# Transformer block: mLSTM and differential attention branches, then product-key expert layer

A Trainium2 kernel in Tile, and a series of changes to it. Each change is traced through the code, then its result is given.

Weights stream from DRAM through `take()`, and each piece is split into a rounded F32R part and its remainder, so that three matmuls per product in `PASS` stand for one fp32 product. The modulated token chunks sit in `hL` and `hC`, and the projection blocks read them while generators queued in `front`, `back` and `side` are advanced by `pump`. Those generators carry the convolution, rope, attention, mLSTM and retrieval work. In the expert layer `u_pair` computes the inputs of Gelu for two expert rows at a time. The gates, and the activations of all but the last four rows, go to `ag_dram`, and lists of used experts gather the value rows that are accumulated in `out_acc`. Tile inserts all semaphores, and pools with a fixed number of slots per tag order the reuse of buffers.

## The inputs

The reference program's inputs, by name, type and shape:

~~~text
x: float32 [1, 256, 2048]
c: float32 [1, 2048]
ctx: float32 [1, 256, 2048]
c_ctx: float32 [2048]
w_mod: float32 [1, 2048, 12288]
b_mod: float32 [1, 12288]
norm1_w: float32 [1, 2048]
w_in: float32 [1, 2048, 11296]
b_in: float32 [1, 11296]
conv_w: float32 [1, 5, 2048]
conv_b: float32 [1, 2048]
m_norm_w: float32 [1, 8, 128]
lambdas: float32 [1, 4, 64]
a_norm_w: float32 [1, 128]
w_pa: float32 [1, 1024, 2048]
w_pb: float32 [1, 1024, 2048]
w_out: float32 [1, 2048, 2048]
norm2_w: float32 [1, 2048]
w_pq: float32 [1, 2048, 2048]
sub_keys: float32 [1, 8, 2, 128, 128]
expert_u: float32 [1, 16384, 2048]
expert_v: float32 [1, 16384, 2048]
final_norm_w: float32 [2048]
~~~

## The kernel

This version passes the check below. Parts that the changes do not touch are left out, as marked.

~~~python
import math
from contextlib import ExitStack
import numpy as np
import concourse.bass as bass
import concourse.tile as tile
from concourse import mybir
import concourse._compat as _compat
def _quiet(msg, *args, **kwargs):
    pass
_compat.warn_once_per_call_stack = _quiet
_compat.log.warn_once_per_call_stack = _quiet
F32 = mybir.dt.float32
F32R = mybir.dt.float32r
F16 = mybir.dt.float16
I32 = mybir.dt.int32
U32 = mybir.dt.uint32
AF = mybir.ActivationFunctionType
OP = mybir.AluOpType
AX = mybir.AxisListType
PSUM = bass.MemoryType.PSUM
DRAM = bass.MemoryType.DRAM
P = 128
D = 2048
T = 256
KT = D // P
HEADS = 8
EPS = 1e-6
LAM_INIT = 0.8 - 0.6 * math.exp(-0.3 * 0)
M_SCALE = 128 ** -0.5
A_SCALE = 64 ** -0.5
NEG = -3.4028235e38
OFF = {"qm": 0, "km": 1024, "vm": 2048, "zm": 3072, "gm": 4096, "qa": 4128, "ka": 5152,
       "va": 6176, "ga": 7200, "gb": 9248}
COLS = {"qm": 1024, "km": 1024, "vm": 1024, "zm": 1024, "qa": 1024, "ka": 1024, "va": 1024,
        "ga": 2048, "gb": 2048}
BLOCKS = [(n, b) for n in ("vm", "km", "va", "ka", "qa", "qm", "zm", "ga", "gb")
          for b in range(COLS[n] // 512)]
N_LIST = P - 4
CAPS = (31, 33, 33)
BASE = (0, 31, 64)
N_BLOCKS = 97
NOWHERE = N_BLOCKS * P
N_EXPERTS = P * P
LIST_ORDER = [b for i in range(33) for b in ([(0, i)] if i < 31 else []) + [(1, i), (2, i)]]
def build(tc, a, dump=None):
    nc = tc.nc
    mm = nc.tensor.matmul
    dump = dump or {}
    def show(name, t, *i):
        if name in dump:
            nc.sync.dma_start(dump[name][i] if i else dump[name], t)
    cst = tc.alloc_tile_pool(name="cst", bufs=1)
    dr = tc.alloc_tile_pool(name="dr", bufs=1, space=DRAM)
    def col(shape, name, src=None, dt=F32):
        t = cst.tile(shape, dt, name=name)
        if src is not None:
            nc.gpsimd.dma_start(t, src)
        return t
    def load(src, pool, bufs, queue=nc.sync):
        r = pool.tile([P, 1024], F32, name="raw", tag="raw", bufs=bufs)
        queue.dma_start(r, src)
        return r
    rings = []
    def stage(src, ring=None):
        if ring is None:
            ring = rings.pop(0)
            rings.append(ring)
        pool, bufs = ring
        r = load(src, pool, bufs[0])
        h = pool.tile([P, 1024], F32R, name="hi", tag="hi", bufs=bufs[1])
        nc.scalar.copy(h, r)
        l = pool.tile([P, 1024], F32R, name="lo", tag="lo", bufs=bufs[2])
        nc.vector.tensor_tensor(l, r, h.bitcast(F32), op=OP.subtract)
        return h, l
    def pieces():
        for i in range(len(BLOCKS)):
            for kp in range(8):
                yield a["w_in"][i, kp]
        for blk in range(4):
            for kp in range(8):
                yield a["w_pb" if kp < 4 else "w_pa"][blk, kp % 4]
        for n in ("w_out", "w_pq"):
            for i in range(32):
                yield a[n][i // 8, i % 8]
        for i in range(2 * P):
            yield a["expert_u"][i // 2, i % 2]
        for i in range(N_LIST, P):
            for hf_ in range(2):
                yield a["expert_v"][i * P:(i + 1) * P, hf_ * 1024:(hf_ + 1) * 1024]
    ahead = []
    todo = pieces()
    look = [1]
    def take():
        while len(ahead) < look[0]:
            src = next(todo, None)
            ahead.append(None if src is None else stage(src))
        return ahead.pop(0)
    def row_to_all(dst, src, n):
        nc.gpsimd.dma_start(dst, bass.AP(tensor=src.tensor, offset=src.offset, ap=[[0, P], [1, n]]))
    def b3(t, n):
        return t.unsqueeze(2).to_broadcast([P, t.shape[1], n])
    ctc = col([P, 2, KT], "ctc")
    nc.sync.dma_start(ctc, a["c_cols"])
    ident = col([P, P], "ident")
    nc.sync.dma_start(ident, a["ident"])
    b1c = col([P, 2, KT], "b1c", a["bmod_cols"])
    nwc = col([P, 2, KT], "nwc", a["norm_cols"])
    sel4 = col([4, 2], "sel4", a["sel4"])
    ones = col([P, P], "ones")
    nc.vector.memset(ones, 1.0)
    mhalf = col([P, 16], "mhalf")
    nc.vector.memset(mhalf, -0.5)
    sf = col([P, KT, 2], "sf")
    mod2 = col([P, 2, KT], "mod2")
    iota = col([P, P], "iota")
    bic = col([P, 64], "bic")
    g_dram = dr.tile([2, KT, P], F32, name="g_dram")
    s_dram = dr.tile([1, D], F32, name="s_dram")
    m_dram = dr.tile([40, T], F32, name="m_dram")
    x1_dram = dr.tile([T, D], F32, name="x1_dram")
    ag_dram = [dr.tile([N_EXPERTS + P, 2 * P], F32, name=f"ag{t}_dram") for t in range(2)]
    over_dram = dr.tile([P, N_LIST], F32, name="over_dram")
    def rstd(pool, ss, n, w, name):
        v = pool.tile([P, w], F32, name=name + "v", bufs=1)
        nc.vector.tensor_scalar(v, ss, 1.0 / n, EPS, op0=OP.mult, op1=OP.add)
        r = pool.tile([P, w], F32, name=name, bufs=1)
        nc.gpsimd.tensor_tensor(r, v, mhalf[:, :w], op=OP.pow)
        return r
    psA = tc.alloc_tile_pool(name="psA", bufs=4, space=PSUM)
    psM = tc.alloc_tile_pool(name="psM", bufs=4, space=PSUM)
    def acc_tile():
        return psA.tile([P, 512], F32, name="acc", tag="acc")
    def m_tile():
        return psM.tile([P, 512], F32, name="m", tag="m")
    gco = tc.alloc_tile_pool(name="gco", bufs=1, side="right")
    acol = gco.tile([P, 2, 40], F32, name="acol")
    ecol = gco.tile([P, 2, 40], F32, name="ecol")
    wcol = gco.tile([P, 2, 40], F32, name="wcol")
    mcol = gco.tile([P, 40], F32, name="mcol")
    mrow = gco.tile([40, T], F32, name="mrow")
    def brow_tile(row, blk):
        b = gco.tile([P, 512], F32, name="brow", tag="brow", bufs=2)
        row_to_all(b, a["b_in_rows"][row, blk * 512:(blk + 1) * 512], 512)
        return b
    hlp = tc.alloc_tile_pool(name="hlp", bufs=1, side="right")
    hcp = tc.alloc_tile_pool(name="hcp", bufs=1, side="right")
    hL = [[hlp.tile([P, 4, T], F32R, name=f"hL{s}{j}") for j in range(4)] for s in range(2)]
    hC = [[hcp.tile([P, 4, T], F32R, name=f"hC{s}{j}") for j in range(4)] for s in range(2)]
    def hT(s, c, k, tok=None):
        t = (hC if c else hL)[s][k // 4][:, k % 4]
        return t if tok is None else t[:, tok * P:(tok + 1) * P]
    PASS = ((0, 0), (0, 1), (1, 0))
    ALL = (0, 1, 2, 3)
# ... lines 154 to 157 left out
    def step(q):
        while q:
            try:
                next(q[0])
                return
            except StopIteration:
                q.pop(0)
    def pump(rate, ahead=2, beside=0):
        for i, (q, r) in enumerate(((front, ahead), (back, rate), (side, beside))):
            credit[i] += r if q else 0
            while credit[i] > 0.99:
                credit[i] -= 1
                step(q)
# ... lines 171 to 179 left out
    def drain():
        while front or back:
            step(front)
            step(back)
    def token_part(acc, hl, kp, lhs, first, last):
        for ti in range(len(acc)):
            for k2 in range(2):
                for i, (sa, sb) in enumerate(PASS):
                    mm(acc[ti], lhsT=lhs(sa, ti, 2 * kp + k2), rhs=hl[sb][:, k2 * 512:(k2 + 1) * 512],
                       start=first and k2 == 0 and i == 0, stop=last and k2 == 1 and i == 2)
    def chan_part(acc, hl, kp, rhs, n, first, last):
        for c in range(4):
            for k2 in range(2):
                k = 2 * kp + k2
                for i, (sa, sb) in enumerate(PASS):
                    for g in range(n):
                        w = (c if n == 1 else g) % 2
                        mm(acc[c][:, g * T:(g + 1) * T],
                           lhsT=hl[sb][:, k2 * 512 + c * P:k2 * 512 + (c + 1) * P], rhs=rhs(sa, g, k),
                           start=first and k2 == 0 and i == 0 and w == 0,
                           stop=last and k2 == 1 and i == 2 and w == 1, skip_group_check=True)
    def h_lhs(s, t, k):
        return hT(s, t // 2, k, t % 2)
    def finish(done, acc):
        g = done(acc)
        if g is not None:
            next(g)
            front.append(g)
    def token_block(lhs, n, done, *rate):
        acc = [acc_tile() for _ in range(n)]
        for kp in range(8):
            token_part(acc, take(), kp, lhs, kp == 0, kp == 7)
            pump(*rate)
        finish(done, acc)
    def half(acc, c):
        return acc[c // 2][:, (c % 2) * T:(c % 2 + 1) * T]
    def chan_block(nk, rhs, n, done, *rate):
        acc = [acc_tile() for _ in range(2 * n)]
        view = acc if n == 2 else [half(acc, c) for c in range(4)]
        for kp in range(nk):
            chan_part(view, take(), kp, rhs, n, kp == 0, kp == nk - 1)
            pump(*rate)
        finish(done, acc)
    stg = tc.alloc_tile_pool(name="stg", bufs=1)
    STG = stg, (3, 3, 3)
    rings.append(STG)
    stx = tc.alloc_tile_pool(name="stx", bufs=1)
    st = tc.alloc_tile_pool(name="st", bufs=1)
    nc.scalar.activation(sf, ctc.rearrange("p s k -> p k s"), AF.Silu)
    s1 = st.tile([P, KT, P], F32R, name="s1")
    nc.vector.memset(s1.bitcast(F32), 0.0)
    nc.scalar.copy(s1[:, :, 0:2], sf)
    nc.vector.tensor_tensor(s1[:, :, 2:4], sf, s1[:, :, 0:2].bitcast(F32), op=OP.subtract)
    x4 = st.tile([P, 4, D], F32, name="x4")
    xt = [x4[:, i, :] for i in range(4)]
    sq = st.tile([P, D], mybir.dt.bfloat16, name="sq")
    gwp = st.tile([P, KT, 104], F32, name="gwp")
    nc.gpsimd.dma_start(gwp, a["w_gate"])
    gbias = cst.tile([104, 1], F32, name="gbias")
# ... lines 239 to 241 left out
    def tokens():
        for i in range(4):
            nc.sync.dma_start(xt[i], (a["x"] if i < 2 else a["ctx"])[(i % 2) * P:(i % 2 + 1) * P, :])
            yield
        for i in range(4):
            ss = st.tile([P, 1], F32, name=f"ss{i}")
            nc.scalar.activation(sq, xt[i], AF.Square, accum_out=ss)
            yield
            rs = rstd(st, ss, D, 1, f"rs{i}")
            nc.vector.tensor_scalar(xt[i], xt[i], rs, None, op0=OP.mult)
            yield
            for j in range(4):
                tp = m_tile()
                for k in range(4):
                    nc.tensor.transpose(tp[:, k * P:(k + 1) * P], xt[i][:, (4 * j + k) * P:(4 * j + k + 1) * P], ident)
                d = xt[i][:, j * 512:(j + 1) * 512]
                (nc.vector.tensor_copy if j % 2 else nc.scalar.copy)(d, tp)
                yield
    vm_brow = brow_tile(1, 0)
    vm_acc = [acc_tile() for _ in range(4)]
    g_ps = m_tile()
    mod1 = {}
    def mod_evac(k, ps):
        r4 = st.tile([4, T], F32, name="r4", tag="r4", bufs=2)
        nc.vector.tensor_copy(r4, ps[0:4, 0:T])
        yield
        pc = m_tile()
        for s in range(2):
            mm(pc[:, 2 * s:2 * s + 2], lhsT=r4[:, s * P:(s + 1) * P], rhs=sel4, start=True, stop=True)
        m = mod1[k]
        for s in range(2):
            nc.vector.tensor_scalar(m[:, s, :], pc[:, 2 * s:2 * s + 2], b1c[:, s, k:k + 1], float(s),
                                    op0=OP.add, op1=OP.add)
        nc.vector.tensor_scalar(m[:, 1, :], m[:, 1, :], nwc[:, 0, k:k + 1], None, op0=OP.mult)
        yield
    def gate_part(k, hf):
        mm(g_ps[0:104, :], lhsT=gwp[:, k, :], rhs=hf, start=k == 0, stop=k == 15)
    hfs = []
    def h_chunk(k):
        mc = mod1[k]
        hf = st.tile([P, 512], F32, name="hf", tag="hf", bufs=2)
        for c in range(2):
            w = slice(c * T, (c + 1) * T)
            nc.scalar.activation(hf[:, w].rearrange("p (i t) -> p i t", i=2), x4[:, 2 * c:2 * c + 2, k * P:(k + 1) * P],
                                 AF.Identity, bias=mc[:, 0, c:c + 1], scale=mc[:, 1, c:c + 1])
        for c in range(2):
            w = slice(c * T, (c + 1) * T)
            nc.vector.tensor_copy(hT(0, c, k), hf[:, w])
            nc.gpsimd.tensor_tensor(hT(1, c, k), hf[:, w], hT(0, c, k).bitcast(F32), op=OP.subtract)
        hfs.append(hf)
        yield
        if k:
            gate_part(k - 1, hfs[k - 1])
        if k == KT - 1:
            yield
            gate_part(k, hf)
        yield
    VM_AT = [(2 * j + 2, 2) for j in range(6)]
    def vm_part(kp):
        token_part(vm_acc, take(), kp, h_lhs, kp == 0, kp == 7)
    back.append(tokens())
    for k in range(KT):
        if k == 3:
            crow = st.tile([KT, P], F32, name="crow")
# ... lines 306 to 308 left out
        mod1[k] = st.tile([P, 2, 2], F32, name="mc", tag="mc", bufs=4)
        ps = m_tile()
        for kp in range(4):
            hl = stage(a["w_mod1"][k, kp], (stx, (4, 3, 3)) if kp % 2 else STG)
            for k4 in range(4):
                for b in range(2):
                    mm(ps[:, 0:T], lhsT=s1[:, 4 * kp + k4, :], rhs=hl[b][:, k4 * T:(k4 + 1) * T],
                       start=kp == 0 and k4 == 0 and b == 0, stop=kp == 3 and k4 == 3 and b == 1)
            pump(4 if k < 2 else 1)
            if (k, kp) in VM_AT:
                vm_part(VM_AT.index((k, kp)))
# ... lines 320 to 323 left out
    look[0] = 2
    for kp, n in ((6, 3), (7, 2)):
        vm_part(kp)
        pump(n)
    look[0] = 3
    drain()
    st.release()
    stx.release()
    SLOT = HEADS * (P + 1)
    t4 = tc.alloc_tile_pool(name="t4", bufs=10, reuse_waits="tile")
    def slot(name):
        return t4.tile([P, SLOT], F32, name=name, tag="t4")
    def s8(t, n=P):
        return t[:, 0:HEADS * n].rearrange("p (h d) -> p h d", h=HEADS)
# ... lines 338 to 342 left out
    mid = tc.alloc_tile_pool(name="mid", bufs=1, reuse_waits="tile")
    cn = mid.tile([P, HEADS, 2, P + 1], F32, name="cn")
    kL = mid.tile([P, HEADS, T], F32, name="kL")
    rope = [mid.tile([P, T], F32, name=n) for n in ("cosT", "sinT")]
    cw = mid.tile([P, 5, 16], F32, name="cw")
    cb = mid.tile([P, 16], F32, name="cb")
# ... lines 349 to 352 left out
    def vm_done(blk, b):
        def f(acc):
            for i in range(4):
                nc.vector.tensor_tensor(vx[i][:, 4 * blk:4 * blk + 4, 0:P],
                                        acc[i].rearrange("p (h d) -> p h d", h=4),
                                        b.rearrange("p (h d) -> p h d", h=4), op=OP.add)
        return f
    def va_done(blk):
        b = brow_tile(0, blk)
        def f(acc):
            for i in range(4):
                nc.vector.tensor_tensor(va[i][:, blk * 512:(blk + 1) * 512], acc[i], b, op=OP.add)
        return f
    vm_done(0, vm_brow)(vm_acc)
    mp = tc.alloc_tile_pool(name="mp", bufs=1, reuse_waits="tile")
    def mod_rest(mp, qs, bufs=4):
        for q in qs:
            part = mp.tile([P, 2, KT], F32, name="part", tag="part", bufs=1)
            bias = mp.tile([P, KT], F32, name="mbias", tag="mbias", bufs=1)
            nc.gpsimd.dma_start(bias, a["bmod_rest"][q])
            for h in range(2):
                cr = mp.tile([P, 1024], F32, name="cr", tag="cr", bufs=1)
                nc.gpsimd.dma_start(cr, s_dram[0:1, h * 1024:(h + 1) * 1024].to_broadcast([P, 1024]))
                for i in range(KT):
                    r = load(a["w_mod2"][q, h, i], mp, bufs, nc.gpsimd)
                    nc.vector.scalar_tensor_tensor(r, r, 1.0, cr, op0=OP.mult, op1=OP.mult,
                                                   accum_out=part[:, h, i:i + 1])
                    yield
            d = mod2[:, q] if q < 2 else bias
            nc.vector.tensor_tensor(part[:, 0], part[:, 0], part[:, 1], op=OP.add)
            nc.vector.tensor_tensor(d, part[:, 0], bias, op=OP.add)
            if q == 1:
                nc.vector.scalar_tensor_tensor(d, d, 1.0, nwc[:, 1], op0=OP.add, op1=OP.mult)
            if q > 1:
                pr = m_tile()
                nc.tensor.transpose(pr[0:KT, 0:P], d, ident)
                row = mp.tile([KT, P], F32, name="grow", tag="grow", bufs=1)
                nc.vector.tensor_copy(row, pr[0:KT, 0:P])
                nc.gpsimd.dma_start(g_dram[q - 2], row)
            yield
    def seg(t, c, d):
        if d == 0:
            return t[0:8, c * T:(c + 1) * T]
        lo = c * T
        return t[32:40, lo + T - 1:(lo - 1 if lo else None):-1]
    def gate_rows():
        gi, gf, lf, t1, cum = [t.rearrange("p n t -> p (n t)")[0:40, 0:512] for t in
                               [mp.tile([P, 2, T + 4], F32, name="xp", tag="xp", bufs=4) for _ in range(3)]
                               + [mp.tile([P, 2, T], F32, name="y", tag="y", bufs=2) for _ in range(2)]]
# ... lines 402 to 406 left out
        sm = mp.tile([40, 8], F32, name="sm")
        dg = mp.tile([40, 40], F32, name="dg")
# ... lines 409 to 455 left out
    def bias_of(name, i):
        return bic[:, bcol[name] + i:bcol[name] + i + 1]
    def conv_in(pool, views, n, bias, bufs):
        xp = pool.tile([P, n, T + 4], F32, name="xp", tag="xp", bufs=bufs)
        nc.vector.memset(xp[:, :, 0:2], 0.0)
        nc.vector.memset(xp[:, :, T + 2:T + 4], 0.0)
        nc.scalar.activation(xp[:, :, 2:T + 2], views.rearrange("p (n t) -> p n t", n=n), AF.Identity, bias=bias)
        return xp
    def conv(pool, xp, ch, n, y=None):
        if y is None:
            y = pool.tile([P, n, T], F32, name="y", tag="y", bufs=2)
# ... lines 467 to 471 left out
        def f(acc):
            xps = [conv_in(mp, acc[c], 2, bias_of("km", 4 * blk + c), 4) for c in range(4)]
            yield
            for c in range(4):
                h = 4 * blk + c
                y = conv(mp, xps[c], 8 + h, 2)
                yield
                nc.scalar.activation(kL[:, h, :], y[:, 0], AF.Silu)
                nc.scalar.activation(y[:, 1], y[:, 1], AF.Silu)
                yield
                tp = m_tile()
                for s in range(2):
                    nc.tensor.transpose(tp[:, s * P:(s + 1) * P], y[:, 1, s * P:(s + 1) * P], ident)
                for s in range(2):
                    nc.scalar.copy(kcx[s][:, h * P:(h + 1) * P], tp[:, s * P:(s + 1) * P])
                yield
        return f
    def swapped(pool, raw):
        rot = pool.tile([P, 4, T], F32, name="rot", tag="rot", bufs=1)
        for b in range(4):
            o = b ^ 1
            nc.gpsimd.dma_start(rot[32 * b:32 * b + 32], raw[32 * o:32 * o + 32])
        return rot
# ... lines 495 to 500 left out
    def ka_done(blk):
        def f(acc):
            raw = mp.tile([P, 4, T], F32, name="kraw", tag="kraw", bufs=1)
            for c in range(4):
                h = 4 * blk + c
                nc.scalar.activation(raw[:, c], acc[c][:, 0:T], AF.Identity, bias=bias_of("ka", h))
                nc.scalar.activation(kA[:, h, T:], acc[c][:, T:], AF.Identity, bias=bias_of("ka", h))
            rot = swapped(mp, raw)
            for _ in range(2):
                yield
            for c in range(0, 4, 2):
                rope_apply(kA[:, 4 * blk + c:4 * blk + c + 2, 0:T], raw[:, c:c + 2], rot[:, c:c + 2])
                yield
        return f
    def ctx_state():
        for h in range(HEADS):
            wvs = []
            for d in range(2):
                for s in range(2):
                    wv = mp.tile([P, P + 1], F32, name="wv", tag="wv", bufs=4)
# ... lines 521 to 531 left out
    def h_rhs(s, g, k):
        return hT(s, g, k)
# ... lines 534 to 541 left out
    kp_ = tc.alloc_tile_pool(name="kp", bufs=1, reuse_waits="tile")
    kA = kp_.tile([P, HEADS, 512], F32, name="kA")
    mp = tc.alloc_tile_pool(name="mq", bufs=1, reuse_waits="tile")
# ... lines 545 to 550 left out
    at = tc.alloc_tile_pool(name="at", bufs=1, side="right", reuse_waits="tile")
    qp = tc.alloc_tile_pool(name="qp", bufs=1, reuse_waits="tile")
    qA = qp.tile([P, HEADS, T], F32, name="qA")
    qL = qp.tile([P, HEADS, T], F32, name="qL")
    sso = at.tile([P, 16], F32, name="sso")
    def qa_done(blk):
        def f(acc):
            raw = at.tile([P, 4, T], F32, name="qraw", tag="qraw", bufs=1)
            for c in range(4):
                nc.scalar.activation(raw[:, c], half(acc, c), AF.Identity, bias=bias_of("qa", 4 * blk + c))
            rot = swapped(at, raw)
            for _ in range(2):
                yield
            for c in range(0, 4, 2):
                rope_apply(qA[:, 4 * blk + c:4 * blk + c + 2, :], raw[:, c:c + 2], rot[:, c:c + 2])
                yield
        return f
    for blk in range(2):
        chan_block(8, h_rhs, 1, qa_done(blk), 2)
    o_all = [slot(f"o{i}")[:, 0:1024] for i in range(2)]
    zs = [slot(f"zs{i}")[:, 0:1024] for i in range(2)]
    lamt = at.tile([P, 256], F32, name="lamt")
    row_to_all(lamt, a["lambdas"], 256)
    anw = at.tile([P, P], F32, name="anw")
    row_to_all(anw, a["a_norm_w"], P)
    nc.vector.tensor_scalar(anw, anw, 1.0 - LAM_INIT, None, op0=OP.mult)
    le = at.tile([P, 4], F32, name="le")
    for i in range(2):
        lp = at.tile([P, 64], F32, name="lp", tag="lp", bufs=1)
        nc.vector.tensor_tensor(lp, lamt[:, i * P:i * P + 64], lamt[:, i * P + 64:(i + 1) * P], op=OP.mult)
        nc.vector.reduce_sum(le[:, i:i + 1], lp, axis=AX.X)
    nc.scalar.activation(le[:, 0:2], le[:, 0:2], AF.Exp)
    nc.vector.tensor_tensor(le[:, 2:3], le[:, 1:2], le[:, 0:1], op=OP.subtract)
    nc.vector.tensor_scalar(le[:, 3:4], le[:, 2:3], -LAM_INIT, None, op0=OP.add)
    nlam = le[:, 3:4]
    def attention():
# ... lines 587 to 589 left out
        def split(h):
            k2 = at.tile([P, 2, 512], F32R, name="k2", tag=("qraw", "rot")[h % 2], bufs=1)
            q2 = at.tile([P, 2, T], F32R, name="q2", tag="q2", bufs=2)
            klo = at.tile([P, 512], F32R, name="klo", tag="klo", bufs=2)
            qlo = at.tile([P, T], F32R, name="qlo", tag="qlo", bufs=2)
# ... lines 595 to 604 left out
        def scores(i):
            h, qt = its[i]
            k2, klo, q2 = parts[h]
            pr = []
            z = at.tile([P, 8], F32, name="z", tag="z", bufs=4)
            for m in range(2):
                r = slice(m * 64, (m + 1) * 64)
                w = slice(qt * P, (qt + 1) * P)
                ps = m_tile()
                mm(ps, lhsT=q2[:, m, w], rhs=k2[:, m], start=True, stop=False)
                mm(ps, lhsT=q2[r, m, w], rhs=klo[r], start=False, stop=True)
                nc.vector.reduce_max(z[:, m:m + 1], ps, axis=AX.X)
                nc.vector.tensor_scalar(z[:, 2 + m:3 + m], z[:, m:m + 1], -A_SCALE, None, op0=OP.mult)
                p = at.tile([P, 512], F32, name="pr", tag="pr", bufs=4)
                nc.scalar.activation(p, ps, AF.Exp, bias=z[:, 2 + m:3 + m], scale=A_SCALE,
                                     accum_out=z[:, 4 + m:5 + m])
                pr.append(p)
            live[i] = pr, z
        def mix(i):
# ... lines 624 to 630 left out
            aT = at.tile([P, 512], F32, name="aT", tag="aT", bufs=2)
# ... lines 632 to 665 left out
    def mlstm():
# ... lines 667 to 671 left out
        def decay(h):
            mb = ml.tile([P, 2 * T], F32, name="mb", tag="mb", bufs=2)
# ... lines 674 to 679 left out
            qs = ml.tile([P, 2, T], F32, name="qs", tag="qs", bufs=2)
            dd = ml.tile([P, 2, 2, T], F32, name="dd", tag="dd", bufs=2)
# ... lines 682 to 705 left out
        def out(h, t):
# ... lines 707 to 714 left out
            nd = ml.tile([P, 2], F32, name="nd", tag="nd", bufs=2)
# ... lines 716 to 722 left out
            j = ml.tile([P, P], F32, name="j", tag="j", bufs=2)
# ... lines 724 to 737 left out
        mnw = ml.tile([P, 1024], F32, name="mnw")
        row_to_all(mnw, a["m_norm_w"], 1024)
        rsm = rstd(ml, ssm, P, 16, "rsm")
        for t in range(2):
            nc.vector.tensor_tensor(s8(hm[t]), s8(hm[t]), b3(rsm[:, t * 8:(t + 1) * 8], P), op=OP.mult)
            zg = ml.tile([P, 1024], F32, name="zg", tag="dd", bufs=2)
# ... lines 744 to 749 left out
    def qm_done(blk):
        def f(acc):
            xps = [conv_in(at, half(acc, c), 1, bias_of("qm", 4 * blk + c), 4) for c in range(4)]
            yield
            for c in range(4):
                h = 4 * blk + c
                conv(at, xps[c], h, 1, qL[:, h:h + 1, :])
                yield
        return f
    def zm_done(blk):
        b = brow_tile(2, blk)
        def f(acc):
            for i in range(2):
                w = slice(blk * 512, (blk + 1) * 512)
                nc.vector.tensor_tensor(zs[i][:, w], acc[i], b, op=OP.add)
        return f
    def gate_done(dst, nm, blk, func):
        def f(acc):
            for c in range(4):
                i = 4 * blk + c
                nc.scalar.activation(dst[blk][:, c, :], half(acc, c), func, bias=bias_of(nm, i))
        return f
# ... lines 772 to 774 left out
    for blk in range(2):
        token_block(h_lhs, 2, zm_done(blk), 2)
    drain()
    at.release()
    ml = tc.alloc_tile_pool(name="ml", bufs=1, side="right", reuse_waits="tile")
    ssm = ml.tile([P, 16], F32, name="ssm")
    mr = tc.alloc_tile_pool(name="mr", bufs=1, reuse_waits="tile")
    side.append(mod_rest(mr, (3,), bufs=3))
    nc.scalar.activation(qL, qL, AF.Silu)
    back.append(mlstm())
    pump(1)
    ga4 = kA.rearrange("p a b -> p (a b)").rearrange("p (b c t) -> p b c t", b=4, c=4)
    ga = [ga4[:, b] for b in range(4)]
# ... lines 788 to 792 left out
    yx = tc.alloc_tile_pool(name="yx", bufs=1, reuse_waits="tile")
    def y_tile(i):
        if i < 6:
            return t4.tile([P, SLOT], F32R, name=f"yT{i}", tag="t4")[:, 0:1024].rearrange("p (k t) -> p k t", k=4)
        return yx.tile([P, 4, T], F32R, name=f"yT{i}")
# ... lines 798 to 811 left out
    def gates_a():
        for c in range(4):
            nc.scalar.activation(ga4[:, :, c], ga4[:, :, c], AF.Sigmoid)
            yield
# ... lines 816 to 821 left out
    mg = tc.alloc_tile_pool(name="mg", bufs=1, side="right", reuse_waits="tile")
    mgT = [mg.tile([P, KT, T], F32R, name=f"mgT{s}") for s in range(2)]
    for blk in range(4):
        def pb_done(acc):
            for c in range(4):
                g = gb[blk][:, c, :]
                nc.vector.tensor_tensor(g, half(acc, c), g, op=OP.mult)
# ... lines 829 to 842 left out
    h2p = tc.alloc_tile_pool(name="h2p", bufs=1, reuse_waits="tile")
    h2 = [[h2p.tile([P, T], F32R, name=f"h2{s}_{k}") for k in range(KT)] for s in range(2)]
    xr = tc.alloc_tile_pool(name="xr", bufs=1, reuse_waits="tile")
    xs = [xr.tile([P, D], F32, name=f"xs{i}") for i in range(2)]
    g1 = xr.tile([P, D], F32, name="g1")
# ... lines 848 to 850 left out
    rp = tc.alloc_tile_pool(name="rp", bufs=1, reuse_waits="tile")
    x1T = rp.tile([P, KT, T], F32, name="x1T")
    ss2 = rp.tile([P, 2, 5], F32, name="ss2")
    def out_done(blk):
        def f(acc):
            w = slice(blk * 512, (blk + 1) * 512)
            for t in range(2):
                y = rp.tile([P, 512], F32, name="y1", tag="y1", bufs=2)
                x = xs[t][:, w]
                nc.vector.tensor_tensor(y, acc[t], g1[:, w], op=OP.mult)
                nc.vector.tensor_tensor(x, x, y, op=OP.add)
                nc.scalar.activation(y, x, AF.Square, accum_out=ss2[:, t, blk:blk + 1])
                if blk < 3:
                    nc.gpsimd.dma_start(x1_dram[t * P:(t + 1) * P, w], x)
                show("x1", x, t, slice(None), w)
                tp = m_tile()
                for c in range(4):
                    nc.tensor.transpose(tp[:, c * P:(c + 1) * P], xs[t][:, (4 * blk + c) * P:(4 * blk + c + 1) * P], ident)
                nc.scalar.copy(x1T[:, 4 * blk:4 * blk + 4, t * P:(t + 1) * P], tp.rearrange("p (c t) -> p c t", c=4))
# ... lines 870 to 877 left out
    for t in range(2):
        dg = rp.tile([P, P], F32, name=f"dg{t}")
# ... lines 880 to 883 left out
    for k in range(KT):
        x = rp.tile([P, T], F32, name="xk", tag="xk", bufs=3)
# ... lines 886 to 894 left out
    tkr = tc.alloc_tile_pool(name="tkr", bufs=1, side="right", reuse_waits="tile")
    slots = [tkr.tile([P, T], F32, name=n) for n in ("i1T", "i2T", "gT")]
    act_tail = tkr.tile([P, P - N_LIST, T], F32, name="act_tail")
    gate_tail = tkr.tile([P, P - N_LIST, T], F32, name="gate_tail")
    idxV = tkr.tile([P, N_BLOCKS], I32, name="idxV")
    idxG = tkr.tile([P, N_BLOCKS], I32, name="idxG")
    n_over = tkr.tile([P, 1], I32, name="n_over")
    tk = tc.alloc_tile_pool(name="tk", bufs=1, side="right", reuse_waits="tile")
    skT = tk.tile([P, 16, P], F32, name="skT")
    nc.gpsimd.dma_start(skT, a["sub_keys"])
    qT = tk.tile([P, 16, T], F32, name="qT")
    for blk in range(4):
        def q_done(acc):
            for c in range(0, 4, 2):
                i = 4 * blk + c
                nc.scalar.copy(qT[:, i:i + 2, :], acc[c // 2].rearrange("p (a b) -> p a b", a=2))
# ... lines 911 to 914 left out
    psG = tc.alloc_tile_pool(name="psG", bufs=2, space=PSUM)
    psS = tc.alloc_tile_pool(name="psS", bufs=6, space=PSUM)
# ... lines 917 to 923 left out
    def retrieve(t):
        def scores(t, i):
            ps = psG.tile([P, 4, P], F32, name="g", tag="g")
            for ii in range(4):
                mm(ps[:, ii, :], lhsT=qT[:, i + ii, t * P:(t + 1) * P], rhs=skT[:, i + ii, :], start=True, stop=True)
            sc = tk.tile([P, 4, P], F32, name="sc", tag="sc", bufs=2)
            nc.scalar.copy(sc, ps)
            return sc
        nxt = scores(t, 0)
        yield
        tv = tk.tile([P, 16, 16], F32, name="tv", tag="tv", bufs=1)
        ti = tk.tile([P, 16, 16], U32, name="ti", tag="ti", bufs=1)
        for i in range(16):
            if i % 4 == 0:
                sc = nxt
            top16(sc[:, i % 4, :], tv[:, i, :], ti[:, i, :])
            if i % 4 == 2 and i < 14:
                nxt = scores(t, i + 2)
            yield
        tif = tk.tile([P, 16, 16], F32, name="tif", tag="tif", bufs=1)
        nc.vector.tensor_copy(tif, ti)
        tv4 = tv.rearrange("p (h s) i -> p h s i", s=2)
        ti4 = tif.rearrange("p (h s) i -> p h s i", s=2)
        gv = tk.tile([P, HEADS, 16], F32, name="gv", tag="gv", bufs=1)
        gp = tk.tile([P, HEADS, 16], U32, name="gp", tag="gp", bufs=1)
        for h in range(HEADS):
            cs = tk.tile([P, 16, 16], F32, name="cs", tag="cs", bufs=2)
# ... lines 951 to 954 left out
        e = tk.tile([P, HEADS, 16], F32, name="e", tag="e", bufs=1)
        z = tk.tile([P, HEADS], F32, name="zz", tag="zz", bufs=1)
# ... lines 957 to 961 left out
        pos = tk.tile([P, 2, HEADS, 16], U32, name="pos", tag="pos", bufs=1)
        nc.vector.tensor_scalar(pos[:, 0], gp, 4, None, op0=OP.logical_shift_right)
        nc.vector.tensor_scalar(pos[:, 1], gp, 15, None, op0=OP.bitwise_and)
        posf = tk.tile([P, 2, HEADS, 16], F32, name="posf", tag="posf", bufs=1)
# ... lines 966 to 968 left out
        for s in range(2):
            oh = tk.tile([P, HEADS, 16, 16], F32, name="oh", tag="oh", bufs=1)
# ... lines 971 to 975 left out
            r = tk.tile([P, HEADS, 16], F32, name="ix", tag=f"ix{s}", bufs=1)
# ... lines 977 to 979 left out
        ps = psG.tile([P, 4, P], F32, name="g", tag="g")
# ... lines 981 to 984 left out
    def u_pair(i1, rate):
        ps = psS.tile([P, 2, T], F32, name="s", tag="s")
        for e in range(2):
            for hf_ in range(2):
                hl = take()
                for kk in range(8):
                    k = hf_ * 8 + kk
                    for i, (sa, sb) in enumerate(PASS):
                        mm(ps[:, e, :], lhsT=hl[sb][:, kk * P:(kk + 1) * P], rhs=h2[sa][k],
                           start=k == 0 and i == 0, stop=k == 15 and i == 2)
                pump(rate)
        return ps
    gm = tc.alloc_tile_pool(name="gm", bufs=1, reuse_waits="tile")
    gates = gm.tile([P, P, P], F32, name="gates")
    most = gm.tile([P, 2, P], F32, name="most")
    i1T, i2T, gT = slots
    def gate_map(t):
        for q in range(0, P, 4):
            ps = psG.tile([P, 4, P], F32, name="g", tag="g")
            for i in range(4):
                at_ = slice(t * P + q + i, t * P + q + i + 1)
                o1 = gm.tile([P, P], F32, name="o1", tag="o1", bufs=4)
                nc.gpsimd.tensor_scalar(o1, iota, i2T[:, at_], None, op0=OP.is_equal)
                o2 = gm.tile([P, P], F32, name="o2", tag="o2", bufs=4)
                nc.vector.tensor_scalar(o2, iota, i1T[:, at_], gT[:, at_], op0=OP.is_equal, op1=OP.mult)
                mm(ps[:, i, :], lhsT=o1, rhs=o2, start=True, stop=True)
            nc.scalar.copy(gates[:, :, q:q + 4], ps.rearrange("p t i -> p i t"))
            yield
        rows = ag_dram[t][0:N_EXPERTS].rearrange("(i p) t -> p i t", p=P)
        for i in range(0, P, 8):
            if i % 16 == 0:
                nc.gpsimd.dma_start(rows[:, i:i + 16, P:2 * P], gates[:, i:i + 16, :])
            nc.vector.reduce_max(most[:, t, i:i + 8], gates[:, i:i + 8, :], axis=AX.X)
            yield
        nc.vector.tensor_copy(gate_tail[:, :, t * P:(t + 1) * P], gates[:, N_LIST:, :])
    def lists():
        ls = tc.alloc_tile_pool(name="ls", bufs=1, side="right", reuse_waits="tile")
        held.append(ls)
        tri = ls.tile([P, P], F32, name="tri")
        nc.gpsimd.affine_select(tri, ones, pattern=[[1, P]], compare_op=OP.is_gt, fill=0.0, base=0,
                                channel_multiplier=-1)
        t0 = ls.tile([P, P], F32, name="t0")
        number = ls.tile([P, N_LIST], F32, name="number")
# ... lines 1028 to 1032 left out
        uses = ls.tile([P, 2, N_LIST], F32, name="uses")
        kind = ls.tile([P, 3, N_LIST], F32, name="kind")
# ... lines 1035 to 1039 left out
        pre, tot = (psG.tile([P, 4, P], F32, name="g", tag="g").rearrange("p a b -> p (a b)")[:, 0:3 * N_LIST]
# ... lines 1041 to 1044 left out
        rank = ls.tile([P, 3, N_LIST], F32, name="rank")
        put = ls.tile([P, 3, N_LIST], F32, name="put")
# ... lines 1047 to 1054 left out
        over = ls.tile([P, N_LIST], F32, name="over")
        place = ls.tile([P, N_LIST], F32, name="place")
# ... lines 1057 to 1068 left out
        placei = ls.tile([P, 2, N_LIST], I32, name="placei")
        hl = ls.tile([P, 2, N_LIST], F32, name="hl")
# ... lines 1071 to 1075 left out
        ps = psG.tile([P, 4, P], F32, name="g", tag="g")
        for i in range(N_LIST):
            o1 = gm.tile([P, P], F32, name="o1", tag="o1", bufs=4)
            nc.gpsimd.tensor_scalar(o1, iota, hl[:, 1, i:i + 1], None, op0=OP.is_equal)
            o2 = gm.tile([P, P], F32, name="o2", tag="o2", bufs=4)
# ... lines 1081 to 1087 left out
        nc.vector.tensor_copy(n_over, t0[:, 0:1])
        e = rank[:, 0, 0:N_BLOCKS]
        hole = rank[:, 1, 0:N_BLOCKS]
        nc.vector.tensor_scalar(e, ps[:, 0, 0:N_BLOCKS], -1.0, None, op0=OP.add)
        nc.vector.tensor_scalar(hole, e, 0.0, float(N_EXPERTS + 1), op0=OP.is_lt, op1=OP.mult)
        nc.vector.tensor_tensor(hole, hole, e, op=OP.add)
        nc.vector.tensor_copy(idxG, hole)
# ... lines 1095 to 1098 left out
    def plan():
        yield from retrieve(0)
        for _ in weave(gate_map(0), retrieve(1)):
            yield
        tk.release()
        yield from gate_map(1)
        yield from lists()
    n = P - N_LIST + 1
    nc.vector.memset(gates[:, 0:2 * n], 0.0)
    for t in range(2):
        nc.gpsimd.dma_start(ag_dram[t][N_LIST * P:].rearrange("(i p) t -> p i t", p=P),
                            gates[:, 0:2 * n].rearrange("p (i s) t -> p i (s t)", s=2))
    back.append(plan())
    pump(1)
    for i1 in range(0, P, 2):
        ps = u_pair(i1, 0.9)
        if i1 >= N_LIST:
            nc.scalar.activation(act_tail[:, i1 - N_LIST:i1 - N_LIST + 2, :], ps, AF.Gelu)
            continue
        act = gm.tile([P, 2, T], F32, name="act", tag="act", bufs=2)
        nc.scalar.activation(act, ps, AF.Gelu)
        for t in range(2):
            rows = ag_dram[t][i1 * P:(i1 + 2) * P].rearrange("(i p) t -> p i t", p=P)
            nc.scalar.dma_start(rows[:, :, 0:P], act[:, :, t * P:(t + 1) * P])
    drain()
    nc.vector.tensor_tensor(act_tail, act_tail, gate_tail, op=OP.mult)
    vst = tc.alloc_tile_pool(name="vst", bufs=1, side="right", reuse_waits="tile")
    FULL = a["expert_v"]
    def stage_list(kind, i):
        b = BASE[kind] + i
        raw = vst.tile([P, D], F32, name="vraw", tag="vraw", bufs=4)
# ... lines 1130 to 1132 left out
        for t in ((0, 1), (0,), (1,))[kind]:
            ag = vst.tile([P, 2 * P], F32, name="ag", tag="ag", bufs=6)
# ... lines 1135 to 1138 left out
    def split(raw):
        h = stg.tile([P, 1024], F32R, name="hi", tag="hi", bufs=3)
        nc.scalar.copy(h, raw)
        l = stg.tile([P, 1024], F32R, name="lo", tag="lo", bufs=3)
        nc.vector.tensor_tensor(l, raw, h.bitcast(F32), op=OP.subtract)
        return h, l
# ... lines 1145 to 1149 left out
    psV = tc.alloc_tile_pool(name="psV", bufs=1, space=PSUM)
    out_acc = [[psV.tile([P, 512], F32, name=f"v{t}{c}") for c in range(4)] for t in range(2)]
    fin = tc.alloc_tile_pool(name="fin", bufs=1, reuse_waits="tile")
    fw, g2, *x1 = [fin.tile([P, D], F32, name=f"fin{i}") for i in range(4)]
    av = tc.alloc_tile_pool(name="av", bufs=2, reuse_waits="tile")
    def halves(src, n, name, bufs):
        r = [av.tile([P, n], F32R, name=f"{name}{s}", tag=f"{name}{s}", bufs=bufs) for s in range(2)]
        nc.scalar.copy(r[0], src)
        nc.vector.tensor_tensor(r[1], src, r[0].bitcast(F32), op=OP.subtract)
        return r
    def v_part(hl, ins, t, hf_, first=False, last=False, cs=(0, 1)):
        for i, (sa, sb) in enumerate(PASS):
            for c in cs:
                mm(out_acc[t][hf_ * 2 + c], lhsT=ins[sa], rhs=hl[sb][:, c * 512:(c + 1) * 512],
                   start=first and i == 0, stop=last and i == 2, skip_group_check=True)
# ... lines 1165 to 1172 left out
    with tc.If(rest > 0):
        with tc.For_i(0, N_LIST, 1) as i:
            col_ = av.tile([P, 1], F32, name="ocol", bufs=1)
            nc.sync.dma_start(col_, over_dram[:, bass.ds(i, 1)])
            for t in range(2):
                ag = av.tile([P, 2 * P], F32, name="oag", bufs=1)
                nc.sync.dma_start(ag, ag_dram[t][bass.ds(i * P, P)])
                w = av.tile([P, P], F32, name="ow", bufs=1)
                nc.vector.scalar_tensor_tensor(w, ag[:, 0:P], col_, ag[:, P:2 * P], op0=OP.mult, op1=OP.mult)
                ins = halves(w, P, "o", 1)
                for hf_ in range(2):
                    raw = av.tile([P, 1024], F32, name="oraw", bufs=1)
# ... lines 1185 to 1190 left out
    def weights_of(ins):
        out = {}
        for t, ag in ins.items():
            w = av.tile([P, P], F32, name="w", tag="w", bufs=4)
# ... lines 1195 to 1197 left out
    def next_list(n):
        if n < len(LIST_ORDER):
            coming.append(stage_list(*LIST_ORDER[n]))
        raw, ins = coming.pop(0)
        return raw, weights_of(ins)
    N_LAST = len(LIST_ORDER) - 3
# ... lines 1204 to 1209 left out
    fn = tc.alloc_tile_pool(name="fn", bufs=1, reuse_waits="tile")
    s4 = fn.tile([P, 2, 5], F32, name="s4")
    def residual(t, c):
        w = slice(c * 512, (c + 1) * 512)
        x = x1[t][:, w]
        y = fn.tile([P, 512], F32, name="yf", tag="yf", bufs=2)
# ... lines 1216 to 1252 left out
def lay_out(inputs):
# ... lines 1254 to 1279 left out
    r["b_in_rows"] = np.stack([b[OFF[n]:OFF[n] + 1024] for n in ("va", "vm", "zm")])
    r["b_in_cols"] = np.concatenate([b[OFF[n]:OFF[n] + COLS[n]].reshape(-1, P) for n in
                                     ("qm", "km", "qa", "ka", "ga", "gb")]).T
    r["conv_w_cols"] = g["conv_w"][0].reshape(5, 16, P).transpose(2, 0, 1)
# ... lines 1284 to 1294 left out
    r["final_norm_w"] = g["final_norm_w"]
    r["ident"] = np.eye(P, dtype=f)
    r["iota"] = np.tile(np.arange(P, dtype=f), (P, 1))
    r["sel4"] = np.array([[1, 0], [0, 1], [1, 0], [0, 1]], f)
    inv = (f(10000.0) ** (-np.arange(0, 32, 2, dtype=f) / f(32))).astype(f)
    t = np.arange(T)
    ang = np.concatenate([(t // 64).astype(f)[:, None] * inv, (t % 64).astype(f)[:, None] * inv], axis=1)
    r["cosT"] = np.tile(np.cos(ang).astype(f).T, (4, 1))
    sin = np.sin(ang).astype(f).T
    r["sinT"] = np.concatenate([-sin, sin, -sin, sin])
    return {k: np.ascontiguousarray(v) for k, v in r.items()}
def kernel(**inputs):
    import concourse.bacc as bacc
# ... lines 1308 to 1310 left out
    a = {k: nc.dram_tensor(k, v.shape, mybir.dt.from_np(v.dtype), kind="ExternalInput").ap() for k, v in arrays.items()}
    a["out"] = nc.dram_tensor("out", (T, D), F32, kind="ExternalOutput").ap()
    with tile.TileContext(nc, schedule_with_timeline_sim=True) as tc:
        build(tc, a)
    r = run_bass_kernel_spmd(nc, [arrays], core_ids=[0])
    return r.results[0]["out"].reshape(1, T, D)
~~~

## The check

Each version is built for the chip and then run in the instruction-level simulator with its race detector on. The run must end, and the outputs must be finite and agree with the reference within bounds. A version can fail by a data race (a PSUM bank conflict among them), a semaphore race, a deadlock, NaN or inf, wrong values, a read of memory that it has not written, or a refusal by the build. The simulator fills memory that was never written with NaN and refuses most reads of bytes that still belong to an earlier tile. Tile gives a tile its slot at its first write; tiles of one tag take their slots in the order in which the code first writes them, while other ready work may be reordered; a deadlock over slots is found when the kernel is built.

## Change 1, to the kernel above

~~~diff
--- before.py
+++ after.py
@@ -36,12 +36,13 @@
 BLOCKS = [(n, b) for n in ("vm", "km", "va", "ka", "qa", "qm", "zm", "ga", "gb")
           for b in range(COLS[n] // 512)]
 N_LIST = P - 4
-CAPS = (31, 33, 33)
-BASE = (0, 31, 64)
-N_BLOCKS = 97
+CAPS = (35, 33, 33)
+BASE = (0, 35, 68)
+N_BLOCKS = sum(CAPS)
 NOWHERE = N_BLOCKS * P
 N_EXPERTS = P * P
-LIST_ORDER = [b for i in range(33) for b in ([(0, i)] if i < 31 else []) + [(1, i), (2, i)]]
+LIST_ORDER = [(0, 0), (0, 1)] + [b for i in range(31) for b in ((0, i + 2), (1, i), (2, i))] + [
+    (0, 33), (1, 31), (0, 34), (2, 31), (1, 32), (2, 32)]
 def build(tc, a, dump=None):
     nc = tc.nc
     mm = nc.tensor.matmul
@@ -983,8 +984,10 @@
             nc.vector.tensor_copy(slots[i][:, t * P:(t + 1) * P], ps[:, i, :])
         yield
     def u_pair(i1, rate):
-        ps = psS.tile([P, 2, T], F32, name="s", tag="s")
+        pss = []
         for e in range(2):
+            ps = psS.tile([P, 2, T], F32, name="s", tag="s")
+            flat = ps.rearrange("p s t -> p (s t)")
             for hf_ in range(2):
                 hl = take()
                 for kk in range(8):
~~~

The change raises the first of `CAPS` to 35, rewrites `LIST_ORDER`, and moves the `ps` allocation of `u_pair` inside its loop over `e`, adding `pss` and `flat`. Two things are to be checked: whether `LIST_ORDER` names each block that `CAPS` allows exactly once, and whether the `ps` that `u_pair` returns holds written results for both experts that the Gelu reads.

`CAPS` is now (35, 33, 33). `LIST_ORDER` gives kind 0 the indices 0 and 1, then `i + 2` over 31 rounds, which is 2 to 32, then 33 and 34: 35 entries. Kinds 1 and 2 each take 0 to 30 from the rounds and 31 and 32 from the tail: 33 entries each. The 101 pairs equal `sum(CAPS)` and none repeats, so this place holds.

`ps = psS.tile([P, 2, T], F32, name="s", tag="s")` now runs once per `e`, so a call makes two tiles. The matmuls still write `ps[:, e, :]`, so the first tile gets only half 0 and the second only half 1. `return ps` hands back the second; `pss` and `flat` are never used.

`nc.scalar.activation(act, ps, AF.Gelu)` reads both halves, and columns 0 to 255 of half 0 have no writer. `psG` and `psS` take 2 + 6 banks, the eight that `psA` and `psM` filled, so those 1024 bytes per partition still belong to an earlier tile. The first Gelu reads them, and a chip would compute from stale sums.

Verdict: it reads memory that it has not written, or goes out of bounds.

Result: the version read memory that it had not written, or went out of bounds.

~~~text
RuntimeError: Attempt to read data for psum tensor s_12557 (id: 269) accessed memory that's potentially conflicting with
  - m_11387 (line 135, 
~~~

## Change 2, to the kernel above

~~~diff
--- before.py
+++ after.py
@@ -36,12 +36,13 @@
 BLOCKS = [(n, b) for n in ("vm", "km", "va", "ka", "qa", "qm", "zm", "ga", "gb")
           for b in range(COLS[n] // 512)]
 N_LIST = P - 4
-CAPS = (31, 33, 33)
-BASE = (0, 31, 64)
-N_BLOCKS = 97
+CAPS = (35, 33, 33)
+BASE = (0, 35, 68)
+N_BLOCKS = sum(CAPS)
 NOWHERE = N_BLOCKS * P
 N_EXPERTS = P * P
-LIST_ORDER = [b for i in range(33) for b in ([(0, i)] if i < 31 else []) + [(1, i), (2, i)]]
+LIST_ORDER = [(0, 0), (0, 1)] + [b for i in range(31) for b in ((0, i + 2), (1, i), (2, i))] + [
+    (0, 33), (1, 31), (0, 34), (2, 31), (1, 32), (2, 32)]
 def build(tc, a, dump=None):
     nc = tc.nc
     mm = nc.tensor.matmul
~~~

The change raises the first of `CAPS` from 31 to 35, moves `BASE` to match, derives `N_BLOCKS` from their sum, and rewrites `LIST_ORDER`. Two things are to be checked: whether `LIST_ORDER` names each block of the three kinds exactly once with an ending that suits `N_LAST`, and whether the buffers sliced to `N_BLOCKS`, such as `rank` and `ps`, are wide enough.

`LIST_ORDER` opens with (0, 0) and (0, 1), adds `(0, i + 2)`, `(1, i)` and `(2, i)` for `i` from 0 to 30, and ends with six pairs. Kind 0 thus has 0 to 34, and kinds 1 and 2 have 0 to 32 each: 35 + 33 + 33 = 101 entries without a repeat. `BASE` (0, 35, 68) maps them to blocks 0 to 34, 35 to 67 and 68 to 100, which fill `N_BLOCKS` = 101 without overlap. `N_LAST` is 98, and the entries from there are (2, 31), (1, 32) and (2, 32), the same three that end the old order. The last block of token half 0 and the last of half 1 are still in the closing group.

`rank` is [P, 3, N_LIST], 124 columns wide, so `rank[:, 0, 0:N_BLOCKS]` takes 101 of 124. `ps[:, 0, 0:N_BLOCKS]` takes 101 of the 128 columns of a [P, 4, P] tile. `idxV` and `idxG` are declared with `N_BLOCKS` columns and grow by 16 bytes per partition each. No slice leaves its tile.

Verdict: it passes the check.

Result: the version passed the check.

## Change 3, to the kernel above

~~~diff
--- before.py
+++ after.py
@@ -926,13 +926,13 @@
             ps = psG.tile([P, 4, P], F32, name="g", tag="g")
             for ii in range(4):
                 mm(ps[:, ii, :], lhsT=qT[:, i + ii, t * P:(t + 1) * P], rhs=skT[:, i + ii, :], start=True, stop=True)
-            sc = tk.tile([P, 4, P], F32, name="sc", tag="sc", bufs=2)
+            sc = tk.tile([P, 4, P], F32, name="sc", tag="sc", bufs=3)
             nc.scalar.copy(sc, ps)
             return sc
         nxt = scores(t, 0)
         yield
-        tv = tk.tile([P, 16, 16], F32, name="tv", tag="tv", bufs=1)
-        ti = tk.tile([P, 16, 16], U32, name="ti", tag="ti", bufs=1)
+        tv = tk.tile([P, 16, 16], F32, name="tv", tag="tv", bufs=2)
+        ti = tk.tile([P, 16, 16], U32, name="ti", tag="ti", bufs=2)
         for i in range(16):
             if i % 4 == 0:
                 sc = nxt
@@ -1103,11 +1103,9 @@
         tk.release()
         yield from gate_map(1)
         yield from lists()
-    n = P - N_LIST + 1
-    nc.vector.memset(gates[:, 0:2 * n], 0.0)
+    nc.vector.memset(gates[:, 0:2], 0.0)
     for t in range(2):
-        nc.gpsimd.dma_start(ag_dram[t][N_LIST * P:].rearrange("(i p) t -> p i t", p=P),
-                            gates[:, 0:2 * n].rearrange("p (i s) t -> p i (s t)", s=2))
+        nc.gpsimd.dma_start(ag_dram[t][N_EXPERTS:], gates[:, 0:2].rearrange("p i t -> p (i t)"))
     back.append(plan())
     pump(1)
     for i1 in range(0, P, 2):
~~~

The change gives `sc`, `tv` and `ti` one more buffer each and zeroes only the rows of `ag_dram` from `N_EXPERTS` on, instead of those from `N_LIST * P`. Two things are to be checked: whether the larger `tk` pool still fits in SBUF beside `gates`, and whether every row of `ag_dram` that is later read has been written in both its halves.

`tk` gains one `sc` of 2048 bytes per partition, one `tv` and one `ti` of 1024 each: 4 KiB. Its printed tiles then come to about 50 KiB. Beside them are `gm` with 73 KiB, 64 of them `gates`, `stg` with 36, `h2p` with 32, `tkr` with 12 and `cst` with under 3. The sum is about 205 KiB, below the roughly 208 usable per partition that the SBUF page of the Trainium skill gives. `tk.release()` comes before `lists()` opens `ls`.

`gates[:, 0:2]` flattens to [P, 256], so the DMA zeroes both halves of the 128 rows from `N_EXPERTS`. `gate_map` writes columns `P:2 * P` of rows 0 to 16383. The `u_pair` loop writes columns `0:P` only for `i1 < N_LIST`, rows 0 to 15871. Rows 15872 to 16383 now lack a first half.

The overflow loop stops at row 15871. The list tiles have `N_LIST` columns, and an empty place, `e` = -1, becomes -1 + `N_EXPERTS` + 1, a zeroed row. The last four expert rows use `act_tail` and `gate_tail` in SBUF, so no half-written row is read.

Verdict: it passes the check.

Result: the version passed the check.

## Change 4, on top of change 2

~~~diff
--- before.py
+++ after.py
@@ -35,6 +35,7 @@
         "ga": 2048, "gb": 2048}
 BLOCKS = [(n, b) for n in ("vm", "km", "va", "ka", "qa", "qm", "zm", "ga", "gb")
           for b in range(COLS[n] // 512)]
+FIRST = (("vm", 0), ("zm", 0))
 N_LIST = P - 4
 CAPS = (35, 33, 33)
 BASE = (0, 35, 68)
@@ -74,8 +75,12 @@
         nc.vector.tensor_tensor(l, r, h.bitcast(F32), op=OP.subtract)
         return h, l
     def pieces():
+        first = [BLOCKS.index(b) for b in FIRST]
+        for kp in range(8):
+            for i in first:
+                yield a["w_in"][i, kp]
         for i in range(len(BLOCKS)):
-            for kp in range(8):
+            for kp in range(8 if i not in first else 0):
                 yield a["w_in"][i, kp]
         for blk in range(4):
             for kp in range(8):
@@ -106,7 +111,7 @@
     nc.sync.dma_start(ident, a["ident"])
     b1c = col([P, 2, KT], "b1c", a["bmod_cols"])
     nwc = col([P, 2, KT], "nwc", a["norm_cols"])
-    sel4 = col([4, 2], "sel4", a["sel4"])
+    sel4 = col([P, 2], "sel4", a["sel4"])
     ones = col([P, P], "ones")
     nc.vector.memset(ones, 1.0)
     mhalf = col([P, 16], "mhalf")
@@ -118,6 +123,7 @@
     g_dram = dr.tile([2, KT, P], F32, name="g_dram")
     s_dram = dr.tile([1, D], F32, name="s_dram")
     m_dram = dr.tile([40, T], F32, name="m_dram")
+    z_dram = dr.tile([T, 512], F32, name="z_dram")
     x1_dram = dr.tile([T, D], F32, name="x1_dram")
     ag_dram = [dr.tile([N_EXPERTS + P, 2 * P], F32, name=f"ag{t}_dram") for t in range(2)]
     over_dram = dr.tile([P, N_LIST], F32, name="over_dram")
@@ -225,12 +231,12 @@
     STG = stg, (3, 3, 3)
     rings.append(STG)
     stx = tc.alloc_tile_pool(name="stx", bufs=1)
+    MOD_BUFS = 11
     st = tc.alloc_tile_pool(name="st", bufs=1)
     nc.scalar.activation(sf, ctc.rearrange("p s k -> p k s"), AF.Silu)
-    s1 = st.tile([P, KT, P], F32R, name="s1")
-    nc.vector.memset(s1.bitcast(F32), 0.0)
-    nc.scalar.copy(s1[:, :, 0:2], sf)
-    nc.vector.tensor_tensor(s1[:, :, 2:4], sf, s1[:, :, 0:2].bitcast(F32), op=OP.subtract)
+    s1 = st.tile([P, KT, 32], F32, name="s1")
+    nc.vector.memset(s1, 0.0)
+    nc.vector.tensor_copy(s1[:, :, 0:2], sf)
     x4 = st.tile([P, 4, D], F32, name="x4")
     xt = [x4[:, i, :] for i in range(4)]
     sq = st.tile([P, D], mybir.dt.bfloat16, name="sq")
@@ -259,12 +265,13 @@
                 (nc.vector.tensor_copy if j % 2 else nc.scalar.copy)(d, tp)
                 yield
     vm_brow = brow_tile(1, 0)
+    zm_brow = brow_tile(2, 0)
     vm_acc = [acc_tile() for _ in range(4)]
     g_ps = m_tile()
     mod1 = {}
     def mod_evac(k, ps):
-        r4 = st.tile([4, T], F32, name="r4", tag="r4", bufs=2)
-        nc.vector.tensor_copy(r4, ps[0:4, 0:T])
+        r4 = st.tile([P, T], F32, name="r4", tag="r4", bufs=2)
+        nc.vector.tensor_copy(r4, ps[:, 0:T])
         yield
         pc = m_tile()
         for s in range(2):
@@ -297,12 +304,20 @@
             yield
             gate_part(k, hf)
         yield
-    VM_AT = [(2 * j + 2, 2) for j in range(6)]
+    zm_acc = []
+    def first_part(j):
+        (vm_part, zm_part)[j % 2](j // 2)
     def vm_part(kp):
         token_part(vm_acc, take(), kp, h_lhs, kp == 0, kp == 7)
+    def zm_part(kp):
+        if kp == 0:
+            zm_acc.extend(m_tile() for _ in range(2))
+        token_part(zm_acc, take(), kp, h_lhs, kp == 0, kp == 7)
     back.append(tokens())
+    part = 0
+    ready = [0]
     for k in range(KT):
-        if k == 3:
+        if k == 4:
             crow = st.tile([KT, P], F32, name="crow")
             nc.gpsimd.dma_start(crow, a["c_row"])
             nc.scalar.activation(crow, crow, AF.Silu)
@@ -310,22 +325,25 @@
         mod1[k] = st.tile([P, 2, 2], F32, name="mc", tag="mc", bufs=4)
         ps = m_tile()
         for kp in range(4):
-            hl = stage(a["w_mod1"][k, kp], (stx, (4, 3, 3)) if kp % 2 else STG)
+            w = load(a["w_mod1"][k, kp], stx, MOD_BUFS)
             for k4 in range(4):
-                for b in range(2):
-                    mm(ps[:, 0:T], lhsT=s1[:, 4 * kp + k4, :], rhs=hl[b][:, k4 * T:(k4 + 1) * T],
-                       start=kp == 0 and k4 == 0 and b == 0, stop=kp == 3 and k4 == 3 and b == 1)
-            pump(4 if k < 2 else 1)
-            if (k, kp) in VM_AT:
-                vm_part(VM_AT.index((k, kp)))
+                mm(ps[32 * k4:32 * k4 + 32, 0:T], lhsT=s1[:, 4 * kp + k4, :], rhs=w[:, k4 * T:(k4 + 1) * T],
+                   start=kp == 0, stop=kp == 3, skip_group_check=True)
+            pump(2 if k < 6 else 1)
+            if kp % 2:
+                if part // 2 * 2 + 1 < ready[0]:
+                    first_part(part)
+                    part += 1
+                ready[0] = len(hfs)
         g = mod_evac(k, ps)
         next(g)
         front.append(g)
         back.append(h_chunk(k))
-    look[0] = 2
-    for kp, n in ((6, 3), (7, 2)):
-        vm_part(kp)
-        pump(n)
+        look[0] = 2
+    while part < 16:
+        first_part(part)
+        part += 1
+        pump(2)
     look[0] = 3
     drain()
     st.release()
@@ -365,6 +383,10 @@
                 nc.vector.tensor_tensor(va[i][:, blk * 512:(blk + 1) * 512], acc[i], b, op=OP.add)
         return f
     vm_done(0, vm_brow)(vm_acc)
+    early = kL.rearrange("p h t -> p (h t)")[:, 0:1024].rearrange("p (i d) -> p i d", i=2)
+    for i in range(2):
+        nc.vector.tensor_tensor(early[:, i], zm_acc[i], zm_brow, op=OP.add)
+        nc.gpsimd.dma_start(z_dram[i * P:(i + 1) * P, :], early[:, i])
     mp = tc.alloc_tile_pool(name="mp", bufs=1, reuse_waits="tile")
     def mod_rest(mp, qs, bufs=4):
         for q in qs:
@@ -570,6 +592,8 @@
         chan_block(8, h_rhs, 1, qa_done(blk), 2)
     o_all = [slot(f"o{i}")[:, 0:1024] for i in range(2)]
     zs = [slot(f"zs{i}")[:, 0:1024] for i in range(2)]
+    for i in range(2):
+        nc.gpsimd.dma_start(zs[i][:, 0:512], z_dram[i * P:(i + 1) * P, :])
     lamt = at.tile([P, 256], F32, name="lamt")
     row_to_all(lamt, a["lambdas"], 256)
     anw = at.tile([P, P], F32, name="anw")
@@ -773,8 +797,7 @@
     back.append(attention())
     for blk in range(2):
         chan_block(8, h_rhs, 1, qm_done(blk), 2)
-    for blk in range(2):
-        token_block(h_lhs, 2, zm_done(blk), 2)
+    token_block(h_lhs, 2, zm_done(1), 2)
     drain()
     at.release()
     ml = tc.alloc_tile_pool(name="ml", bufs=1, side="right", reuse_waits="tile")
@@ -1296,7 +1319,7 @@
     r["final_norm_w"] = g["final_norm_w"]
     r["ident"] = np.eye(P, dtype=f)
     r["iota"] = np.tile(np.arange(P, dtype=f), (P, 1))
-    r["sel4"] = np.array([[1, 0], [0, 1], [1, 0], [0, 1]], f)
+    r["sel4"] = np.tile(np.eye(32, 2, dtype=f), (4, 1))
     inv = (f(10000.0) ** (-np.arange(0, 32, 2, dtype=f) / f(32))).astype(f)
     t = np.arange(T)
     ang = np.concatenate([(t // 64).astype(f)[:, None] * inv, (t % 64).astype(f)[:, None] * inv], axis=1)
~~~

The change runs the `w_mod1` matmuls in plain fp32 over four column tiles, and computes the first `zm` block beside the first `vm` block, parking it in `z_dram`. Two things are to be checked: whether each `first_part` call, including those after the loop, follows the `h_chunk` writes of the `hT` chunks it reads, and whether `psM` serves its other tiles while `zm_acc` and `g_ps` are held.

`h_chunk(k)` writes `hT(s, c, k)` in its first step, and it joins `back` only after the four `pump` calls of round `k`. `tokens()` takes 28 steps, so chunks 0 and 1 are written in round 3, and from round 6 on each round writes chunk `k - 1` at its first `pump`. The test `part // 2 * 2 + 1 < ready[0]` keeps parts inside the loop behind those writes. Parts 0 to 3 run in rounds 4 and 5, then part `k - 2` runs in round `k`. In round 15, part 13 runs at `kp` 1 with `ready[0]` at 14, and at `kp` 3 part 14 would need 15 < 15.

The loop ends with `part` = 14 and `h_chunk(15)` just appended, not stepped. `while part < 16:` calls `first_part(14)` at once, before any `pump`. That is `vm_part(7)`, which reads chunks 14 and 15. Chunk 14 is written; `hT(0, 0, 15, 0)` lies in `hL[0][3][:, 3]`, and nothing has written it. No edge can order a read behind a write issued later, so a chip would read garbage too.

In `psM`, `g_ps` and `zm_acc` hold three of four slots; `ps` and `pc` take turns in the fourth.

Verdict: it reads memory that it has not written, or goes out of bounds.

Result: the version read memory that it had not written, or went out of bounds.

~~~text
RuntimeError: Attempt to read data for sbuf tensor hL03_109 (id: 25) accessed memory that's uninitialized
~~~
